# A change to a kernel

A Trainium2 kernel in raw Bass. Each change is traced through the code before it is run; then its result is given, and at the end why.

## The inputs

From the reference program:

~~~python
D_MODEL = 1024
BATCH = 1
SEQ = 256
DEPTH = 1
CHUNK = 64
N_META = 16
Q_BLOCK = 128
ROPE_THETA = 10000.0
NORM_EPS = 1e-6
NEG_INF = -1e30
FOX_HEADS = 8
FOX_HEAD_DIM = 64
DSA_HEADS = 8
Q_RANK = 256
KV_RANK = 128
QK_NOPE_DIM = 64
QK_ROPE_DIM = 32
V_HEAD_DIM = 64
IDX_HEADS = 4
IDX_HEAD_DIM = 64
IDX_ROPE_DIM = 32
IDX_TOPK_MAX = 256
N_EXPERTS = 32
TOP_K = 4
D_EXPERT = D_MODEL
SWIGLU_ALPHA = 1.702
SWIGLU_LIMIT = 7.0
EXPERT_BLOCK = 128
FOX_WIDTH = FOX_HEADS * FOX_HEAD_DIM
DSA_WIDTH = DSA_HEADS * V_HEAD_DIM
IN_SPLITS = (FOX_WIDTH, FOX_WIDTH, FOX_WIDTH, FOX_HEADS, Q_RANK, KV_RANK, QK_ROPE_DIM, IDX_HEAD_DIM, IDX_HEADS, D_MODEL, D_MODEL)
D_IN = sum(IN_SPLITS)
kernel_name = 'hybrid_fox_dsa_moe_meta_layer'
_drawn_inputs = setup_inputs
def setup_inputs(seed: int = 0) -> dict:
    key = jax.random.key(seed)
    ks = jax.random.split(key, 24)
    f32 = jnp.float32
    L = DEPTH
    def nrm(k, shape, scale):
        return jax.random.normal(k, shape, f32) * scale
    def gain(k, shape):
        return 1.0 + 0.02 * jax.random.normal(k, shape, f32)
    return {
        'x': nrm(ks[0], (BATCH, SEQ, D_MODEL), 1.0),
        'meta_tokens': nrm(ks[1], (N_META, D_MODEL), 1.0),
        'norm_mix_g': gain(ks[2], (L, D_MODEL)),
        'w_in': nrm(ks[3], (L, D_MODEL, D_IN), D_MODEL ** -0.5),
        'b_forget': nrm(ks[4], (L, FOX_HEADS), 0.1),
        'q_norm_g': gain(ks[5], (L, Q_RANK)),
        'w_uq': nrm(ks[6], (L, Q_RANK, DSA_HEADS * (QK_NOPE_DIM + QK_ROPE_DIM)), Q_RANK ** -0.5),
        'kv_norm_g': gain(ks[7], (L, KV_RANK)),
        'w_uk': nrm(ks[8], (L, DSA_HEADS, QK_NOPE_DIM, KV_RANK), KV_RANK ** -0.5),
        'w_uv': nrm(ks[9], (L, DSA_HEADS, KV_RANK, V_HEAD_DIM), KV_RANK ** -0.5),
        'w_qidx': nrm(ks[10], (L, Q_RANK, IDX_HEADS * IDX_HEAD_DIM), Q_RANK ** -0.5),
        'kidx_ln_g': gain(ks[11], (L, IDX_HEAD_DIM)),
        'kidx_ln_b': nrm(ks[12], (L, IDX_HEAD_DIM), 0.02),
        'w_branch_a': nrm(ks[13], (L, FOX_WIDTH, D_MODEL), FOX_WIDTH ** -0.5),
        'w_branch_b': nrm(ks[14], (L, DSA_WIDTH, D_MODEL), DSA_WIDTH ** -0.5),
        'w_out': nrm(ks[15], (L, D_MODEL, D_MODEL), D_MODEL ** -0.5),
        'norm_ffn_g': gain(ks[16], (L, D_MODEL)),
        'w_router': nrm(ks[17], (L, D_MODEL, N_EXPERTS), D_MODEL ** -0.5),
        'b_router': nrm(ks[18], (L, N_EXPERTS), 0.01),
        'w_gate_up': nrm(ks[19], (L, N_EXPERTS, D_MODEL, 2 * D_EXPERT), D_MODEL ** -0.5),
        'b_gate_up': nrm(ks[20], (L, N_EXPERTS, 2 * D_EXPERT), 0.01),
        'w_down': nrm(ks[21], (L, N_EXPERTS, D_EXPERT, D_MODEL), D_EXPERT ** -0.5),
        'b_down': nrm(ks[22], (L, N_EXPERTS, D_MODEL), 0.01),
        'norm_final_g': gain(ks[23], (D_MODEL,)),
    }
def setup_inputs(seed=0):
    import zlib
    import numpy as np
    out = dict(_drawn_inputs(seed))
    spreads = {}
    factors = {'kv_norm_g': 3.241, 'b_gate_up': 8.0, 'b_down': 8.0, 'norm_final_g': 2.904}
    for name, (base, spread) in spreads.items():
        noise = np.random.default_rng([zlib.crc32(name.encode()), seed]).standard_normal(out[name].shape)
        drawn = base * np.exp(spread * noise) if base else spread * noise
        out[name] = jnp.asarray(drawn.astype(out[name].dtype))
    for name, factor in factors.items():
        out[name] = (out[name] * factor).astype(out[name].dtype)
    return out
~~~

## The kernel

This version passes the check below. Parts that the changes do not touch are left out, as marked.

~~~python
import concourse.bass as bass
from concourse import mybir
from contextlib import ExitStack
P = 128
D = 1024
SEQ = 256
META = 16
KEYS = META + SEQ
CH = D // P
HEADS = 8
HD = 64
NOPE, ROPE = 64, 32
QK = NOPE + ROPE
QRANK, KVRANK = 256, 128
IH, ID = 4, 64
TOPK_SEL = 64
EXPERTS, TOPK = 32, 4
ARENA = 31800
CAP = 64
PAIRS = EXPERTS // 2
RCOLS = EXPERTS + 2
# ... lines 22 to 26 left out
MID = 8 + QRANK + KVRANK + ROPE + ID + IH
C_GA = C_MID + MID
C_GB = C_GA + D
D_IN = C_GB + D
M_F, M_CQ, M_CKV, M_KR, M_KI, M_IW = 0, 8, 264, 392, 424, 488
TILES = [(P, META), (P, META + P), (META, 0)]
WIDTH = [META + P, META + 2 * P]
K_ID, K_LT, K_ONE, K_FM, K_CM, K_IOTA, K_COS, K_SIN = 0, 128, 256, 384, 656, 928, 992, 1040
K_THR = 1088
# ... lines 36 to 44 stand in the diff
LAST_READ = [("mid", 2)] * 2 + [("ka", 1), ("ka", 3), ("qa", 1), ("qa", 3)] + [("va", 2)] * 2 \
    + [("gate", 2 * m + 1) for m in range(8)] + [("ba", 3)] * 2 + [("bb", 3)] * 2 \
    + [None] * 2 + [("out", 1, 1)] * 2
V_MIX, V_FFN, V_Q, V_KV, V_ROWS = 0, 8, 16, 18, 19
LATENT = 32
def mixer_jobs():
    jobs = ["vec"]
    jobs += [("xT", 0, 0), ("xT", 0, 1), ("mid", 0), ("xT", 1, 0), ("xT", 1, 1), ("mid", 1)]
    jobs += [("xT", 2, 0), ("mid", 2), "vec2"]
    jobs += [("ka", k) for k in range(4)]
# ... lines 55 to 82 left out
def build(nc, x, meta, w_in, b_forget, w_uq, w_uk, w_uv, w_qidx, kln_g, kln_b, w_a, w_b, w_out,
          norm_mix_g, norm_ffn_g, q_norm_g, kv_norm_g, w_router, b_router, w_gu, b_gu, w_dn, b_dn,
# ... lines 85 to 91 left out
    with ctx:
        def sb(name, cols, dt=f32):
            return ctx.enter_context(nc.sbuf_tensor(name, [P, cols], dt))
        def sem(name):
            return ctx.enter_context(nc.semaphore(name))
        ring = sb("ring", NSLOT * SLOT)
        kst = sb("kst", KCOLS)
        h1 = sb("h1", 2 * D)
        vraw = sb("vraw", P)
        vT = sb("vT", V_ROWS)
        biasT = sb("biasT", 16 * EXPERTS)
        wr = sb("wr", CH * EXPERTS)
        bfor = sb("bfor", HEADS)
        klng = sb("klng", ID)
        klnb = sb("klnb", ID)
        brt = sb("brt", EXPERTS)
        st = sb("st", 64)
        rk = sb("rk", 8 * EXPERTS)
        gates = sb("gates", 2 * RCOLS)
        rank = sb("rank", 2 * RCOLS)
        top8 = sb("top8", 16)
        npf = sb("npf", 4)
        npi = sb("npi", 1, i32)
        arena = sb("arena", ARENA)
        at = [0]
        def take(n):
            at[0] += n
            assert at[0] <= ARENA, at[0]
            return arena[:, at[0] - n:at[0]]
        xs = take(3 * D)
# ... lines 122 to 131 left out
        kk = take(3 * 96).rearrange("p (t n) -> p t n", t=3)
        sq = take(3 * 96)
        logf = take(4 * 24)
        gaS = take(CH * SEQ)
        gbS = take(CH * SEQ)
        oaT = take(4 * SEQ).rearrange("p (c k) -> p c k", c=4)
        obT = take(4 * SEQ).rearrange("p (c k) -> p c k", c=4)
        at[0] = tail = max(at[0], 15 * D)
        xnT = take(CH * KEYS).rearrange("p (c k) -> p c k", c=CH)
# ... lines 141 to 146 left out
        pr = take(3 * KEYS)
        sm = take(3 * KEYS)
# ... lines 149 to 156 stand in the diff
        rt = xs[:, 2048:2048 + 1024]
        gaS = gaS.rearrange("p (c k) -> p c k", c=CH)
        gbS = gbS.rearrange("p (c k) -> p c k", c=CH)
        qcat = qcat.rearrange("p (h k) -> p h k", h=HEADS)
        kcat = kcat.rearrange("p (h k) -> p h k", h=HEADS)
# ... lines 162 to 167 stand in the diff
        pT = pT.rearrange("p (b t k) -> p b t k", b=4, t=3)
        logf = logf.rearrange("p (a n) -> p a n", a=4)
        at[0] = 0
        hs = take(2 * D).rearrange("p (t n) -> p t n", t=2)
        hT = take(CH * SEQ).rearrange("p (c k) -> p c k", c=CH)
        xg = take(CH * P).rearrange("p (c j) -> p c j", c=CH)
        braw = arena[0:EXPERTS, at[0]:at[0] + 2 * D]
        gl = take(2 * D).rearrange("p (e n) -> p e n", e=2)
# ... lines 176 to 179 left out
        yr = take(D)
# ... lines 181 to 183 left out
        gfin = take(D)
        bdn = take(D)[0:EXPERTS, :]
        which = take(P)[0:EXPERTS, :]
        fin = gl.rearrange("p e n -> p (e n)").rearrange("p (t n) -> p t n", t=2)
        assert at[0] <= tail
        ident = kst[:, K_ID:K_ID + P]
# ... lines 190 to 197 left out
        psum = ctx.enter_context(nc.psum_tensor("psum", [P, 8 * 512], f32))
        bank = [psum[:, n * 512:(n + 1) * 512] for n in range(8)]
        def banks(a, b):
            return psum[:, a * 512:b * 512]
        s_x = [sem(f"x_tile{t}_loaded") for t in range(3)]
        s_vec = sem("feature_vectors_loaded")
# ... lines 204 to 208 left out
        s_btf = sem("biases_transposed")
        s_bT = sem("biases_in_sbuf")
# ... lines 211 to 218 stand in the diff
        s_clear = sem("pool_cleared")
        s_ss = sem("x_squares_summed")
# ... lines 221 to 246 left out
        s_hs = sem("h_scaled")
        s_half = sem("first_half_of_projection_done")
# ... lines 249 to 258 left out
        s_gl = sem("gate_up_rows_in_sbuf")
# ... lines 260 to 281 left out
        def job_bank(name):
            return bank[JOB[name] % ROT]
# ... lines 284 to 287 left out
        def fill_end(last, name):
            last.then_inc(filled[JOB[name] % ROT], 1)
        def wait_filled(eng, name):
            eng.wait_ge(filled[JOB[name] % ROT], JOB[name] // ROT + 1)
        def empty_end(last, name):
            last.then_inc(emptied[JOB[name] % ROT], 1)
# ... lines 294 to 311 stand in the diff
                wait_filled(sp, LAST_READ[n - NSLOT])
            sp.dma_start(dst, src).then_inc(slot_loaded[n % NSLOT], 16)
        def in_cols(sp, n, col, width):
            load(sp, n, slot(n)[:, 0:CH * width].rearrange("p (c n) -> p c n", c=CH),
                 w_in_v[:, :, col:col + width])
        def in_rows(sp, n, w, row):
            load(sp, n, slot(n).rearrange("p (k n) -> p k n", k=2),
                 w[0, row:row + 2 * P, :].rearrange("(k p) n -> p k n", p=P))
        def vector_rows(eng, dram, row, rows, loaded):
            eng.dma_start(vraw[row:row + rows, :], dram.rearrange("a (c p) -> (a c) p", p=P)).then_inc(loaded, 16)
        @block.sync
        def _(sp):
            sp.dma_start(h1[:, 0:D], x[0, 0:P, :]).then_inc(s_x[0], 16)
            sp.dma_start(kst[:, 0:P], consts[:, 0:P]).then_inc(s_idn, 16)
            in_cols(sp, 0, C_MID, MID // 2)
            sp.dma_start(h1[:, D:2 * D], x[0, P:2 * P, :]).then_inc(s_x[1], 16)
            sp.dma_start(xs[0:META, 2 * D:3 * D], meta).then_inc(s_x[2], 16)
            in_cols(sp, 1, C_MID + MID // 2, MID // 2)
            for k in range(2):
                in_cols(sp, 2 + k, C_KA + 256 * k, 256)
            for k in range(2):
                in_cols(sp, 4 + k, C_QA + 256 * k, 256)
            for k in range(2):
                in_cols(sp, 6 + k, C_VA + 256 * k, 256)
            for k in range(4):
                in_cols(sp, 8 + k, C_GA + 256 * k, 256)
            for k in range(4):
                in_cols(sp, 12 + k, C_GB + 256 * k, 256)
            for k in range(2):
                in_rows(sp, 16 + k, w_a, 256 * k)
            for k in range(2):
                in_rows(sp, 18 + k, w_b, 256 * k)
            for k in range(4):
                in_rows(sp, 20 + k, w_out, 256 * k)
# ... lines 346 to 389 stand in the diff
            n_pass = sp.value_load(npi[0:1, 0:1], min_val=1, max_val=SEQ // CAP)
# ... lines 391 to 397 stand in the diff
                for n in range(2):
                    sp.wait_ge(s_fin, 2 * t + n + 1)
                    col = slice(n * 512, (n + 1) * 512)
                    sp.dma_start(out[0, t * P:(t + 1) * P, col], fin[:, t, col]).then_inc(s_out, 16)
            sp.wait_ge(s_out, 64)
        @block.gpsimd
        def _(pool):
            nc.gpsimd.memset(st[:], 1.0).then_inc(s_clear, 1)
            nc.gpsimd.memset(mid[:, 2, :], 0.0).then_inc(s_clear, 1)
            vector_rows(pool, q_norm_g, LATENT, 2, s_vec2)
            vector_rows(pool, kv_norm_g, LATENT + V_KV - V_Q, 1, s_vec2)
            for dst, src in ((bfor, b_forget), (klng, kln_g), (klnb, kln_b), (brt, b_router)):
                pool.dma_start(dst[:], src.broadcast_to([P, dst.shape[1]])).then_inc(s_late, 16)
            pool.dma_start(kst[:, P:KCOLS], consts[:, P:KCOLS]).then_inc(s_kst, 16)
            pool.dma_start(wuk.rearrange("p (k r) -> p k r", k=4),
                           w_uk[0].rearrange("(k a) n r -> (a n) k r", a=2)).then_inc(s_mixw, 16)
            pool.dma_start(wuv.rearrange("p (h v) -> p h v", h=HEADS),
# ... lines 415 to 422 stand in the diff
            nc.gpsimd.memset(qaT[HD:HD + 1, :, :], 1.0).then_inc(s_clear, 1)
            wait_emptied(pool, "FT")
            for h in range(HEADS):
                pool.dma_start(kaT[HD:HD + 1, h, :], nF[h:h + 1, :]).then_inc(s_nf, 16)
# ... lines 427 to 433 stand in the diff
                sc.wait_ge(s_x[t], 16)
                src = h1[:, t * D:(t + 1) * D] if t < 2 else xs[0:META, 2 * D:3 * D]
                sc.activation(qtok[0:rows, 0, :], src, ACT.Square, accum_out=st[0:rows, t:t + 1]).then_inc(s_ss, 1)
                sc.wait_ge(s_ms, t + 1)
                sc.activation(st[:, 3 + t:4 + t], st[:, 3 + t:4 + t], ACT.Sqrt).then_inc(s_sd, 1)
            def copy_out(name, dst, src):
                wait_filled(sc, name)
                empty_end(sc.activation(dst, src, ACT.Copy), name)
            def strips_out(name, dst, width):
                wait_filled(sc, name)
                for j in range(4):
                    ins = sc.activation(dst[0:META, 2, j * width:(j + 1) * width],
                                        job_bank(name)[32 * j:32 * j + META, 0:width], ACT.Copy)
                empty_end(ins, name)
# ... lines 448 to 455 left out
            sc.activation(e, e, ACT.Exp, scale=-1.0).then_inc(s_ach, 1)
# ... lines 457 to 488 left out
            for n in range(2 * IH):
# ... lines 490 to 494 left out
                ins = sc.activation(rel[:, n % 3, 0:WIDTH[t]], job_bank(name)[:, 0:WIDTH[t]], ACT.Relu,
                                    scale=IH ** -0.5 * ID ** -0.5)
# ... lines 497 to 506 left out
            def output_tile(n):
                sc.wait_ge(s_pv, 4 * n + 4)
                dst = (oaT if n < 2 else obT)[:, :, (n % 2) * P:(n % 2 + 1) * P]
                sc.activation(dst, bank[6 + n % 2].rearrange("p (c k) -> p c k", c=4), ACT.Copy).then_inc(s_on, 1)
            for i, (b, t, h) in enumerate(ITEMS):
# ... lines 512 to 515 left out
                sc.activation(pr[:, i % 3, 0:w], sm[:, i % 3, 0:w], ACT.Exp, scale=-1.0,
                              bias=st[:, 16 + i % 3:17 + i % 3],
                              accum_out=rk[:, i:i + 1]).then_inc(s_exp, 1)
                if i % 2 == 1:
                    name = ("gate", i // 2)
                    dst = (gaS if i < 16 else gbS)[:, i // 2 % CH, :]
                    wait_filled(sc, name)
                    empty_end(sc.activation(dst, job_bank(name)[:, 0:SEQ], ACT.Sigmoid), name)
# ... lines 524 to 526 left out
            sc.dma_start(braw, b_gu[0]).then_inc(s_bias, 16)
            sc.activation(st[:, 60:61], st[:, 61:62], ACT.Sqrt)
            for t in range(2):
                for n in range(2):
                    wait_emptied(sc, ("out", t, n))
                sc.activation(sg.rearrange("p e n -> p (e n)"), h1[:, t * D:(t + 1) * D], ACT.Square,
                              accum_out=st[:, 20 + t:21 + t]).then_inc(s_hss, 1)
# ... lines 534 to 541 stand in the diff
                sc.wait_ge(s_rmx, t + 1)
                sc.activation(rk[:, 64 + 32 * t:96 + 32 * t], rk[:, 32 * t:32 * t + 32], ACT.Exp,
                              bias=st[:, 24 + t:25 + t]).then_inc(s_rex, 1)
            sc.wait_ge(s_btf, 1)
            sc.activation(biasT[:], job_bank(("out", 1, 0)), ACT.Copy).then_inc(s_bT, 1)
            sc.wait_ge(s_np, 1)
            n_pass = sc.value_load(npi[0:1, 0:1], min_val=1, max_val=SEQ // CAP)
            with sc.Fori(0, n_pass) as b:
                with sc.Fori(0, TURNS) as j:
                    turn = sc.snap(b * TURNS + j)
                    for u in range(UNROLL):
                        g = turn * UNROLL + u
                        sc.wait_ge(s_pgf, g + 1)
# ... lines 555 to 561 stand in the diff
                        sc.activation(yr[:, 0:512], bank[2], ACT.Copy).then_inc(s_y, 1)
                        down_done(sc, turn, u)
                        sc.activation(yr[:, 512:D], bank[3], ACT.Copy).then_inc(s_y, 1)
            sc.activation(st[:, 60:61], st[:, 61:62], ACT.Sqrt)
            for t in range(2):
                sc.wait_ge(s_acc[t], n_pass * PAIRS)
                sc.activation(hs[:, t, :], h1[:, t * D:(t + 1) * D], ACT.Square,
# ... lines 569 to 572 left out
        def _(dve):
# ... lines 574 to 579 left out
            def scaled(dst, src, vec, cols):
# ... lines 581 to 589 left out
            def input_scale(t):
                rows = TILES[t][0]
                dve.wait_ge(s_ss, t + 1)
                v.tensor_scalar(st[:, 3 + t:4 + t], st[:, t:t + 1], 1.0 / D, EPS, ALU.mult, ALU.add).then_inc(s_ms, 1)
                dve.wait_ge(s_sd, t + 1)
                link(v.reciprocal(st[:, 3 + t:4 + t], st[:, 3 + t:4 + t]))
                src = h1[:, t * D:(t + 1) * D] if t < 2 else xs[0:META, 2 * D:3 * D]
                v.tensor_scalar(xs[0:rows, t * D:(t + 1) * D], src, st[0:rows, 3 + t:4 + t], None,
                                ALU.mult).then_inc(s_xs, 1)
            def input_features(t):
                rows, col = TILES[t]
                for n in range(2 if t < 2 else 1):
                    name = ("xT", t, n)
                    wait_filled(dve, name)
                    cs = 4 if t < 2 else CH
                    src = job_bank(name)[:, 0:cs * rows].rearrange("p (c k) -> p c k", c=cs)
                    empty_end(scaled(xnT[:, 4 * n:4 * n + cs, col:col + rows], src,
                                     vT[:, V_MIX + 4 * n:V_MIX + 4 * n + cs], [cs, rows]), name)
# ... lines 608 to 614 stand in the diff
                input_scale(t)
                input_features(t)
# ... lines 617 to 622 left out
            wait_filled(dve, "vec2")
            empty_end(v.tensor_copy(vT[:, V_Q:V_ROWS], job_bank("vec2")[:, 0:V_ROWS - V_Q]), "vec2")
            wait_emptied(dve, "vec2")
            ki = mid[:, :, M_KI:M_KI + ID]
            kc = kk[:, :, 0:ID]
# ... lines 628 to 656 left out
            for n, o in enumerate((0, ID)):
                last = rope4(kk[:, :, o:o + 16], kk[:, :, o + 16:o + 32], kk[:, :, o:o + 16],
                             kk[:, :, o + 16:o + 32], cos, sin, tmp3[4 * n:4 * n + 4])
            last.then_inc(s_kk, 1)
# ... lines 661 to 687 left out
            for n in range(2 * IH):
# ... lines 689 to 691 left out
                base = cmask[:, KEYS - w:KEYS] if h == 0 else isc[:, t, 0:w]
# ... lines 693 to 696 left out
            for t in range(2):
                w = WIDTH[t]
                for r in range(TOPK_SEL // 8):
                    src = isc[:, t, 0:w] if r == 0 else wrk[:, t, 0:w]
# ... lines 701 to 705 left out
            for i in range(len(ITEMS) + 2):
                if i < len(ITEMS):
# ... lines 708 to 710 left out
                    scale = (QK if b else HD) ** -0.5
# ... lines 712 to 714 left out
                    ins = v.tensor_tensor_reduce(out=sm[:, i % 3, 0:w], in0=job_bank(("S", i))[:, 0:w],
                                                 in1=mask, scale=-scale, scalar=3e38, op0=ALU.add,
                                                 op1=ALU.min, accum_out=st[:, 16 + i % 3:17 + i % 3])
# ... lines 718 to 725 left out
                if i >= 2:
# ... lines 727 to 731 left out
                    src = job_bank(("PT", k))
# ... lines 733 to 743 left out
            for m in range(4):
                name = ("bb", m)
                wait_filled(dve, name)
                for k in range(2):
                    wait_emptied(dve, ("gate", CH + 2 * m + k))
# ... lines 749 to 769 left out
            def gathered(n):
                for k in range(2):
                    dve.wait_ge(s_gath, n * 2 + (k + 1))
                    scaled(xg[:, 4 * k:4 * k + 4, :], bank[k].rearrange("p (c j) -> p c j", c=4),
                           vT[:, V_FFN + 4 * k:V_FFN + 4 * k + 4], [4, P]).then_inc(s_xg, 1)
            def add_rows(n):
                for t in range(2):
                    dve.wait_ge(s_sc, n * 2 + (t + 1))
                    half = h1[:, t * D:(t + 1) * D]
                    v.tensor_tensor(half, half, banks(4 + 2 * t, 6 + 2 * t), ALU.add).then_inc(s_acc[t], 1)
# ... lines 780 to 788 left out
            def features_out(t, n):
                name = ("hT", t, n)
                wait_filled(dve, name)
                src = job_bank(name).rearrange("p (c k) -> p c k", c=4)
# ... lines 793 to 853 left out
            with dve.Fori(0, n_pass) as b:
                with dve.Fori(0, TURNS) as j:
                    turn = dve.snap(b * TURNS + j)
# ... lines 857 to 862 left out
                    for u in range(UNROLL):
                        g = turn * UNROLL + u
                        pair = j * (2 * UNROLL) + 2 * u
# ... lines 866 to 870 left out
                        gate_pair(bass.ds(pair + 2, 2)).then_inc(s_pick, 1)
                        for e in range(2):
                            rows = banks(6, 8).rearrange("p (m j) -> p m j", m=8)
# ... lines 874 to 890 left out
                    assert step[0] == UNROLL * STEPS
                v.tensor_scalar(rank[:], rank[:], -float(CAP), None, ALU.add).then_inc(s_moe, 1)
                dve.wait_ge(s_moe, (b * TURNS + TURNS) * (UNROLL * STEPS) + (b + 1))
            dve.wait_ge(s_gfin, 16)
            dve.wait_ge(s_fss, 2)
            v.tensor_scalar(st[:, 30:32], st[:, 28:30], 1.0 / D, EPS, ALU.mult, ALU.add).then_inc(s_fms, 1)
            dve.wait_ge(s_fsd, 1)
            link(v.reciprocal(st[:, 30:32], st[:, 30:32]))
            for t in range(2):
                for n in range(2):
                    col = slice(n * 512, (n + 1) * 512)
                    v.scalar_tensor_tensor(fin[:, t, col], h1[:, t * D + n * 512:t * D + (n + 1) * 512],
# ... lines 903 to 905 left out
        def _(pe):
            mm = nc.tensor.matmul
            tr = nc.tensor.transpose
# ... lines 909 to 915 stand in the diff
            for _ in range(WARM_UP):
# ... lines 917 to 923 stand in the diff
                for n in range(2 if t < 2 else 1):
                    name = ("xT", t, n)
                    fill_begin(pe, name)
                    for c in range(4 if t < 2 else CH):
                        ins = tr(job_bank(name)[:, c * rows:(c + 1) * rows],
                                 xs[0:rows, t * D + (4 * n + c) * P:t * D + (4 * n + c + 1) * P],
                                 ident[0:rows, 0:rows])
                    fill_end(ins, name)
            half = MID // 2
            def mid_block(t, s):
                rows, col = TILES[t]
# ... lines 935 to 939 left out
                loaded(s)
                for c in range(CH):
                    ins = mm(job_bank(name)[:, s * half:(s + 1) * half], xnT[:, c, col:col + rows],
# ... lines 943 to 952 left out
            def meta_strips(name, width, weight):
                fill_begin(pe, name)
                chunks = CH if weight(0, 1) is not None else 1
# ... lines 956 to 960 left out
                fill_end(ins, name)
            q = MID // 4
            wait_emptied(pe, ("xT", 2, 0))
            meta_strips(("mid", 2), q, lambda j, c: win(j // 2, half)[:, c, (j % 2) * q:(j % 2 + 1) * q])
            n = V_ROWS - V_Q
            pe.wait_ge(s_vec2, 32)
            fill_begin(pe, "vec2")
            fill_end(tr(job_bank("vec2")[:, 0:n], vraw[LATENT:LATENT + n, :],
                        ident[LATENT:LATENT + n, LATENT:LATENT + n]), "vec2")
            def feature_major(name, s, k, cols, width):
                fill_begin(pe, name)
                loaded(s)
                for c in range(CH):
                    ins = mm(job_bank(name)[:, 0:width], win(s)[:, c, k * P:(k + 1) * P],
                             xnT[:, c, cols:cols + width], start=c == 0, stop=c == CH - 1)
                fill_end(ins, name)
# ... lines 977 to 981 left out
            for c in range(2):
                for t in range(2):
                    ins = tr(job_bank(name)[:, c * SEQ + t * P:c * SEQ + (t + 1) * P],
                             mid[:, t, M_CQ + c * P:M_CQ + (c + 1) * P], ident)
            fill_end(ins, name)
# ... lines 987 to 1036 left out
            def fox_values(t):
                name = ("va", t)
                rows, col = TILES[t]
# ... lines 1040 to 1108 left out
            def values(j):
# ... lines 1110 to 1119 left out
                for k in list(range(t + 1)) + [2]:
                    rows = META if k == 2 else P
# ... lines 1122 to 1126 left out
            def branch_block(kind, m):
                b, src, s0 = (0, oaT, 16) if kind == "ba" else (1, obT, 18)
# ... lines 1129 to 1162 left out
            def project(t, n, c0, c1):
# ... lines 1164 to 1166 left out
                for c in range(c0, c1):
                    if t == 0 and n == 0 and c % 2 == 0:
                        pe.wait_ge(s_mg, c // 2 + 1)
                        loaded(20 + c // 2)
                    w = slot(20 + c // 2).rearrange("p (k n) -> p k n", k=2)[:, c % 2, :]
                    ins = mm(job_bank(name), gaS[:, c, t * P:(t + 1) * P], w[:, n * 512:(n + 1) * 512],
                             start=c == 0, stop=c == CH - 1)
                if c1 == CH:
                    fill_end(ins, name)
                return ins
            def residual_features(t, n):
                name = ("hT", t, n)
                fill_begin(pe, name)
# ... lines 1180 to 1186 stand in the diff
                wrv = wr[:].rearrange("p (c e) -> p c e", c=CH)
                for c in range(4 * n, 4 * n + 4):
                    ins = mm(bank[7 - t][:, 0:EXPERTS], hT[:, c, t * P:(t + 1) * P], wrv[:, c, :],
                             start=c == 0, stop=c == CH - 1)
                if n == 1:
                    ins.then_inc(s_rt, 1)
            def gather(k):
                for c in range(4):
                    for t in range(2):
                        ins = mm(bank[k][:, c * P:(c + 1) * P], hs[:, t, (4 * k + c) * P:(4 * k + c + 1) * P],
                                 pick[:, t, :], start=t == 0, stop=t == 1)
                ins.then_inc(s_gath, 1)
            def gather_first(t, k):
                for c in range(4):
                    ins = mm(bank[k][:, c * P:(c + 1) * P], hs[:, t, (4 * k + c) * P:(4 * k + c + 1) * P],
# ... lines 1202 to 1207 left out
            ins.then_inc(s_half, 1)
# ... lines 1209 to 1216 left out
            pe.wait_ge(s_wr, 16)
            route(0, 0)
            route(0, 1)
            residual_features(1, 0)
# ... lines 1221 to 1228 stand in the diff
            wait_emptied(pe, ("out", 1, 0))
            bias_features(0)
# ... lines 1231 to 1234 left out
            mm(rb[:, 96:160], ones, mk[0].unsqueeze(1).broadcast_to([P, 2, EXPERTS]), start=True,
# ... lines 1236 to 1239 left out
            pe.wait_ge(s_hs, 1)
# ... lines 1241 to 1250 left out
            pe.wait_ge(s_hs, 2)
# ... lines 1252 to 1256 left out
                wait_emptied(pe, last_jobs[n])
            def expert_pair(turn, u):
# ... lines 1259 to 1267 stand in the diff
                        ins = tr(bank[6 + m // 4][:, (m % 4) * P:(m % 4 + 1) * P],
                                 gl[:, e, m * P:(m + 1) * P], ident)
                    ins.then_inc(s_tf, 1)
                for e in range(2):
                    for c in range(CH):
                        if e == 0 and c % 4 == 0:
                            pe.wait_ge(s_xg, g * 2 + (c // 4 + 1))
                        if e == 0 and c == 2:
                            pe.wait_ge(s_pick, g + 1)
                            for t in range(2):
                                ins = tr(bank[0][:, t * P:(t + 1) * P], pickg[:, t, :], ident)
# ... lines 1279 to 1293 stand in the diff
                            for n in range(2):
                                for h in range(2):
# ... lines 1296 to 1301 left out
                features(1)
                gather(1)
# ... lines 1304 to 1318 stand in the diff
                for t in range(2):
# ... lines 1320 to 1326 left out
            with pe.Fori(0, n_pass) as b:
                with pe.Fori(0, TURNS) as j:
                    turn = pe.snap(b * TURNS + j)
                    for u in range(UNROLL):
                        expert_pair(turn, u)
_INS = ['x', 'meta_tokens', 'w_in', 'b_forget', 'w_uq', 'w_uk', 'w_uv', 'w_qidx', 'kidx_ln_g', 'kidx_ln_b',
        'w_branch_a', 'w_branch_b', 'w_out', 'norm_mix_g', 'norm_ffn_g', 'q_norm_g', 'kv_norm_g',
        'w_router', 'b_router', 'w_gate_up', 'b_gate_up', 'w_down', 'b_down', 'norm_final_g']
def _constants(np):
# ... lines 1336 to 1344 left out
    half = ROPE // 2
    inv = (np.float32(10000.0) ** (-np.arange(half, dtype=np.float32) / np.float32(half))).astype(np.float32)
    for t, (rows, col) in enumerate(TILES):
# ... lines 1348 to 1373 left out
~~~

## The check

Each version is built for the chip and then run in the instruction-level simulator with its race detector on. The run must end, and the outputs must be finite and agree with the reference within bounds. A version can fail by a data race, a semaphore race, a deadlock, NaN or inf, wrong values, a read of memory that it has not written, or a refusal by the build. The simulator fills memory that was never written with NaN and refuses most reads of bytes that still belong to an earlier tile.

## Change 1, to the kernel above

~~~diff
--- before.py
+++ after.py
@@ -36,9 +36,14 @@
 KCOLS = 1092
 SLOT = 2048
 NSLOT = 8
-ESLOT = 16
 MIX_LOADS = 24
-PAIR_LOADS = 24
+GU_ROWS = 2
+DN_ROWS = 2 * GU_ROWS
+EWIDTH = GU_ROWS * 2 * D
+ESLOT = 2 * NSLOT * SLOT // EWIDTH
+GU_LOADS = CH // GU_ROWS
+DN_LOADS = CH // DN_ROWS
+PAIR_LOADS = 2 * (GU_LOADS + DN_LOADS)
 UNROLL = 2
 TURNS = PAIRS // UNROLL
 USES = UNROLL * PAIR_LOADS // ESLOT
@@ -149,8 +154,8 @@
         selb = take(2 * KEYS)
         wrk = take(2 * KEYS)
         ukT = take(512)
-        assert at[0] - tail >= (ESLOT - NSLOT) * SLOT
-        more = arena[:, tail:tail + (ESLOT - NSLOT) * SLOT]
+        assert at[0] - tail >= NSLOT * SLOT
+        more = arena[:, tail:tail + NSLOT * SLOT]
         rel = oaT.rearrange("p c k -> p (c k)")[:, 0:3 * KEYS]
         wq = gaS.rearrange("p (c n) -> p c n", c=2)
         qtok = gbS.rearrange("p (t n) -> p t n", t=2)
@@ -162,6 +167,7 @@
         isc = isc.rearrange("p (t k) -> p t k", t=2)
         wrk = wrk.rearrange("p (t k) -> p t k", t=2)
         selb = selb.rearrange("p (t k) -> p t k", t=2)
+        gain = pr[0:GU_LOADS, 0:GU_ROWS * P]
         pr = pr.rearrange("p (t k) -> p t k", t=3)
         sm = sm.rearrange("p (t k) -> p t k", t=3)
         rel = rel.rearrange("p (t k) -> p t k", t=3)
@@ -211,8 +217,9 @@
         s_late = sem("late_vectors_loaded")
         s_wr = sem("router_loaded")
         s_gfin = sem("final_gain_loaded")
-        slot_loaded = [sem(f"slot{n}_loaded") for n in range(ESLOT)]
-        slot_used = [sem(f"slot{n}_used") for n in range(ESLOT)]
+        slot_loaded = [sem(f"slot{n}_loaded") for n in range(NSLOT)]
+        wide_loaded = [sem(f"wide_slot{n}_loaded") for n in range(ESLOT)]
+        wide_used = [sem(f"wide_slot{n}_used") for n in range(ESLOT)]
         last_half = [sem(f"last_chunk_of_expert{e}_loaded") for e in range(2)]
         filled = [sem(f"bank{n}_filled") for n in range(ROT)]
         emptied = [sem(f"bank{n}_emptied") for n in range(ROT)]
@@ -294,18 +301,18 @@
         def wait_emptied(eng, name):
             eng.wait_ge(emptied[JOB[name] % ROT], JOB[name] // ROT + 1)
         def gate_up_done(eng, turn, u, e):
-            k = PAIR_LOADS * u + 8 * e + 7
-            eng.wait_ge(slot_used[place(k)], turn * USES + (k // ESLOT + 1))
+            k = PAIR_LOADS * u + GU_LOADS * e + GU_LOADS - 1
+            eng.wait_ge(wide_used[k % ESLOT], turn * USES + (k // ESLOT + 1))
         def down_done(eng, turn, u):
             k = PAIR_LOADS * u + PAIR_LOADS - 1
-            eng.wait_ge(slot_used[place(k)], turn * USES + (k // ESLOT + 1))
+            eng.wait_ge(wide_used[k % ESLOT], turn * USES + (k // ESLOT + 1))
+        def strided(row, c, j):
+            return row.rearrange("q (b p j) -> q b j p", p=P, j=j)[:, c // j, c % j, :]
         def slot(n):
             return ring[:, (n % NSLOT) * SLOT:(n % NSLOT + 1) * SLOT]
-        def place(k):
-            return (k + NSLOT) % ESLOT
         def eslot(k):
-            n = place(k)
-            return ring[:, n * SLOT:(n + 1) * SLOT] if n < NSLOT else more[:, (n - NSLOT) * SLOT:(n - NSLOT + 1) * SLOT]
+            home, n = divmod(k % ESLOT, ESLOT // 2)
+            return (ring if home else more)[:, n * EWIDTH:(n + 1) * EWIDTH]
         w_in_v = w_in[0].rearrange("(c p) n -> p c n", p=P)
         def load(sp, n, dst, src):
             if n >= NSLOT:
@@ -346,44 +353,50 @@
             def expert_load(j, kk):
                 u, k = divmod(kk, PAIR_LOADS)
                 pair = j * (2 * UNROLL) + 2 * u
-                if k < 16:
-                    src = w_gu[0, bass.ds(pair + k // 8, 1), (k % 8) * P:(k % 8 + 1) * P, :]
-                    sp.dma_start(eslot(kk), src.rearrange("e p n -> p (e n)")).then_inc(slot_loaded[place(kk)], 16)
-                elif k < PAIR_LOADS - 2:
-                    r = 2 * P * ((k - 16) // 2)
-                    src = w_dn[0, bass.ds(pair + k % 2, 1), r:r + 2 * P, :]
-                    sp.dma_start(eslot(kk).rearrange("p (k n) -> p k n", k=2),
-                                 src.rearrange("e (k p) n -> p (e k) n", p=P)).then_inc(slot_loaded[place(kk)], 16)
-                elif k == PAIR_LOADS - 2:
-                    for half in range(2):
-                        for e in range(2):
-                            r = (CH - 2 + half) * P
-                            sp.dma_start(eslot(kk + e)[:, half * D:(half + 1) * D],
-                                         w_dn[0, bass.ds(pair + e, 1), r:r + P, :].rearrange("e p n -> p (e n)")
-                                         ).then_inc(last_half[e] if half else slot_loaded[place(kk + e)], 16)
+                n = kk % ESLOT
+                if k < 2 * GU_LOADS:
+                    r = (k % GU_LOADS) * GU_ROWS * P
+                    src = w_gu[0, bass.ds(pair + k // GU_LOADS, 1), r:r + GU_ROWS * P, :]
+                    sp.dma_start(eslot(kk), src.rearrange("e (p j) n -> p (e j n)", j=GU_ROWS)
+                                 ).then_inc(wide_loaded[n], 16)
+                    return
+                i, e = divmod(k - 2 * GU_LOADS, 2)
+                rows = w_dn[0, bass.ds(pair + e, 1), i * DN_ROWS * P:(i + 1) * DN_ROWS * P, :].rearrange(
+                    "e (p j) n -> p (e j n)", j=DN_ROWS)
+                if i < DN_LOADS - 1:
+                    sp.dma_start(eslot(kk), rows).then_inc(wide_loaded[n], 16)
+                else:
+                    half = EWIDTH // 2
+                    sp.dma_start(eslot(kk)[:, 0:half], rows[:, 0:half]).then_inc(wide_loaded[n], 16)
+                    if e == 1:
+                        expert_tails(pair, kk)
+            def expert_tails(pair, kk):
+                half = EWIDTH // 2
+                for e in range(2):
+                    rows = w_dn[0, bass.ds(pair + e, 1), D - DN_ROWS * P:D, :].rearrange(
+                        "e (p j) n -> p (e j n)", j=DN_ROWS)
+                    sp.dma_start(eslot(kk - 1 + e)[:, half:EWIDTH], rows[:, half:EWIDTH]).then_inc(last_half[e], 16)
             def rest_of_turn(turn, j):
                 for kk in range(ESLOT, UNROLL * PAIR_LOADS):
-                    sp.wait_ge(slot_used[place(kk)], turn * USES + kk // ESLOT)
-                    if kk % PAIR_LOADS == PAIR_LOADS - 2:
-                        continue
-                    if kk % PAIR_LOADS == PAIR_LOADS - 1:
-                        kk -= 1
+                    sp.wait_ge(wide_used[kk % ESLOT], turn * USES + kk // ESLOT)
                     expert_load(j, kk)
             def whole_pass(turn0):
                 with sp.Fori(0, TURNS - 1) as j:
                     rest_of_turn(turn0 + j, j)
                     for kk in range(ESLOT):
-                        sp.wait_ge(slot_used[place(kk)], (turn0 + j) * USES + USES)
+                        sp.wait_ge(wide_used[kk], (turn0 + j) * USES + USES)
                         expert_load(j + 1, kk)
                 rest_of_turn(turn0 + (TURNS - 1), TURNS - 1)
             sp.wait_ge(s_pv, len(ITEMS) // 2)
             for kk in range(ESLOT):
-                if place(kk) < NSLOT:
-                    job = LAST_READ[MIX_LOADS - NSLOT + place(kk)]
-                    if job is None:
-                        sp.wait_ge(s_half, 1)
-                    else:
-                        wait_filled(sp, job)
+                if kk >= ESLOT // 2:
+                    per = EWIDTH // SLOT
+                    for n in range(per * (kk - ESLOT // 2), per * (kk - ESLOT // 2 + 1)):
+                        job = LAST_READ[MIX_LOADS - NSLOT + n]
+                        if job is None:
+                            sp.wait_ge(s_half, 1)
+                        else:
+                            wait_filled(sp, job)
                 expert_load(0, kk)
             whole_pass(0)
             sp.wait_ge(s_np, 1)
@@ -391,7 +404,7 @@
             with sp.If(n_pass > 1):
                 with sp.Fori(1, n_pass) as b:
                     for kk in range(ESLOT):
-                        sp.wait_ge(slot_used[place(kk)], b * (TURNS * USES))
+                        sp.wait_ge(wide_used[kk], b * (TURNS * USES))
                         expert_load(0, kk)
                     whole_pass(b * TURNS)
             for t in range(2):
@@ -415,8 +428,8 @@
                            w_uv[0].rearrange("h r v -> r h v")).then_inc(s_mixw, 16)
             pool.dma_start(wq[:, :, 0:768], w_uq[0].rearrange("(c p) n -> p c n", p=P)).then_inc(s_mixw, 16)
             pool.dma_start(wq[:, :, 768:1024], w_qidx[0].rearrange("(c p) n -> p c n", p=P)).then_inc(s_mixw, 16)
-            pool.dma_start(wr[:].rearrange("p (c e) -> p c e", c=CH),
-                           w_router[0].rearrange("(c p) e -> p c e", p=P)).then_inc(s_wr, 16)
+            pool.dma_start(wr[:].rearrange("p (b n) -> p b n", b=GU_LOADS),
+                           w_router[0].rearrange("(b p j) e -> p b (j e)", p=P, j=GU_ROWS)).then_inc(s_wr, 16)
             for t in range(2):
                 for n in range(2):
                     wait_filled(pool, ("xT", t, n))
@@ -427,7 +440,8 @@
         @block.scalar
         def _(sc):
             vector_rows(sc, norm_mix_g, V_MIX, CH, s_vec)
-            vector_rows(sc, norm_ffn_g, V_FFN, CH, s_vec)
+            sc.dma_start(gain,
+                         norm_ffn_g.rearrange("a (c n) -> (a c) n", c=GU_LOADS)).then_inc(s_vec, 16)
             sc.wait_ge(s_clear, 1)
             sc.activation(st[:, 60:61], st[:, 61:62], ACT.Sqrt)
             for t, (rows, _) in enumerate(TILES):
@@ -534,8 +548,9 @@
                 sc.wait_ge(s_hms, t + 1)
                 sc.activation(st[:, 22 + t:23 + t], st[:, 22 + t:23 + t], ACT.Sqrt).then_inc(s_hsd, 1)
                 sc.wait_ge(s_hri, t + 1)
-                sc.activation(hs[:, t, :], h1[:, t * D:(t + 1) * D], ACT.Copy,
-                              scale=st[:, 22 + t:23 + t]).then_inc(s_hs, 1)
+                sc.activation(hs[:, t, :].rearrange("q (b j p) -> q b j p", p=P, j=GU_ROWS),
+                              h1[:, t * D:(t + 1) * D].rearrange("q (b p j) -> q b j p", p=P, j=GU_ROWS),
+                              ACT.Copy, scale=st[:, 22 + t:23 + t]).then_inc(s_hs, 1)
             sc.dma_start(bdn, b_dn[0]).then_inc(s_bdn, 16)
             sc.dma_start(gfin, norm_final_g.rearrange("(a n) -> a n", a=1).broadcast_to([P, D])).then_inc(s_gfin, 16)
             for t in range(2):
@@ -555,7 +570,10 @@
                         sc.activation(pickgT, bank[0][:, 0:2 * P], ACT.Copy).then_inc(s_pgt, 1)
                         for e in range(2):
                             gate_up_done(sc, turn, u, e)
-                            sc.activation(gl[:, e, :], banks(2 + 2 * e, 4 + 2 * e), ACT.Copy).then_inc(s_gl, 1)
+                            sc.activation(gl[:, e, :].rearrange("q (b j p) -> q b j p", p=P, j=DN_ROWS),
+                                          banks(2 + 2 * e, 4 + 2 * e)
+                                          .rearrange("q (b p j) -> q b j p", p=P, j=DN_ROWS),
+                                          ACT.Copy).then_inc(s_gl, 1)
                             sc.wait_ge(s_glu, g * 2 + (e + 1))
                             sc.activation(sg[:, e, :], glu[:, e, :], ACT.Sigmoid, scale=1.702).then_inc(s_sig, 1)
                         sc.wait_ge(s_dn0, g + 1)
@@ -608,7 +626,9 @@
             dve.wait_ge(s_clear, 1)
             input_scale(0)
             wait_filled(dve, "vec")
-            empty_end(v.tensor_copy(vT[:, 0:V_Q], job_bank("vec")[:, 0:V_Q]), "vec")
+            v.tensor_copy(vT[:, V_FFN:V_Q].rearrange("p (b j) -> p b j", j=GU_ROWS),
+                          job_bank("vec")[:, V_FFN:V_Q].rearrange("p (j b) -> p b j", j=GU_ROWS))
+            empty_end(v.tensor_copy(vT[:, 0:V_FFN], job_bank("vec")[:, 0:V_FFN]), "vec")
             wait_emptied(dve, "vec")
             input_features(0)
             for t in (1, 2):
@@ -909,7 +929,7 @@
             def loaded(n):
                 pe.wait_ge(slot_loaded[n % NSLOT], 16 * (n // NSLOT + 1))
             def used(last, n):
-                last.then_inc(slot_used[place(n)], 1)
+                last.then_inc(wide_used[n % ESLOT], 1)
             def win(n, width=256):
                 return slot(n)[:, 0:CH * width].rearrange("p (c n) -> p c n", c=CH)
             pe.wait_ge(s_clear, 2)
@@ -917,7 +937,12 @@
                 mm(bank[7][:, 0:MID], mid[:, 2, 0:P], mid[:, 2, :], start=True, stop=True)
             pe.wait_ge(s_idn, 16)
             pe.wait_ge(s_vec, 32)
-            fill_end(tr(job_bank("vec")[:, 0:V_Q], vraw[0:V_Q, :], ident[0:V_Q, 0:V_Q]), "vec")
+            tr(job_bank("vec")[:, 0:V_FFN], vraw[0:V_FFN, :], ident[0:V_FFN, 0:V_FFN])
+            ffn = gain.rearrange("q (p j) -> q j p", j=GU_ROWS)
+            for j in range(GU_ROWS):
+                ins = tr(job_bank("vec")[:, V_FFN + j * GU_LOADS:V_FFN + (j + 1) * GU_LOADS], ffn[:, j, :],
+                         ident[0:GU_LOADS, 0:GU_LOADS])
+            fill_end(ins, "vec")
             def input_rows(t):
                 rows = TILES[t][0]
                 pe.wait_ge(s_xs, t + 1)
@@ -1180,7 +1205,7 @@
                 wait_emptied(pe, ("out", t, n))
                 for c in range(4):
                     ins = tr(job_bank(name)[:, c * P:(c + 1) * P],
-                             h1[:, t * D + (4 * n + c) * P:t * D + (4 * n + c + 1) * P], ident)
+                             strided(h1[:, t * D:(t + 1) * D], 4 * n + c, GU_ROWS), ident)
                 fill_end(ins, name)
             def route(t, n):
                 wait_emptied(pe, ("hT", t, n))
@@ -1221,8 +1246,9 @@
             project(1, 1, 6, 8)
             def bias_features(m0):
                 for m in range(m0, m0 + 8):
-                    ins = tr(job_bank(("out", 1, 0))[:, m * EXPERTS:(m + 1) * EXPERTS], braw[:, m * P:(m + 1) * P],
-                             ident[0:EXPERTS, 0:EXPERTS])
+                    h, c = divmod(m, CH)
+                    ins = tr(job_bank(("out", 1, 0))[:, m * EXPERTS:(m + 1) * EXPERTS],
+                             strided(braw[:, h * D:(h + 1) * D], c, DN_ROWS), ident[0:EXPERTS, 0:EXPERTS])
                 return ins
             last_jobs = {JOB[name] % ROT: name for name in JOBS[-ROT:]}
             pe.wait_ge(s_bias, 16)
@@ -1259,9 +1285,7 @@
                 g = turn * UNROLL + u
                 base = PAIR_LOADS * u
                 def arrived(k):
-                    n = place(base + k)
-                    before = MIX_LOADS // NSLOT if n < NSLOT else 0
-                    pe.wait_ge(slot_loaded[n], turn * (16 * USES) + 16 * (before + (base + k) // ESLOT + 1))
+                    pe.wait_ge(wide_loaded[(base + k) % ESLOT], turn * (16 * USES) + 16 * ((base + k) // ESLOT + 1))
                 def features(e):
                     pe.wait_ge(s_gl, g * 2 + (e + 1))
                     for m in range(CH):
@@ -1279,15 +1303,17 @@
                             ins.then_inc(s_pgf, 1)
                         if e == 1 and c == 0:
                             pe.wait_ge(s_pick, g + 2)
-                        k = 8 * e + c
-                        arrived(k)
+                        k, j = GU_LOADS * e + c // GU_ROWS, c % GU_ROWS
+                        if j == 0:
+                            arrived(k)
                         for n in range(2):
                             for h in range(2):
                                 ins = mm(bank[2 + 2 * e + n][h * CAP:(h + 1) * CAP, :],
                                          xg[:, c, e * CAP:(e + 1) * CAP],
-                                         eslot(base + k)[:, h * D + n * 512:h * D + (n + 1) * 512],
+                                         eslot(base + k)[:, (2 * j + h) * D + n * 512:(2 * j + h) * D + (n + 1) * 512],
                                          start=c == 0, stop=c == CH - 1)
-                        used(ins, base + k)
+                        if j == GU_ROWS - 1:
+                            used(ins, base + k)
                         if e == 1 and c == 1:
                             features(0)
                         if e == 1 and c == 2:
@@ -1304,15 +1330,16 @@
                 pe.wait_ge(s_act, g * 2 + 2)
                 for c, n in [(c, n) for c in range(CH) for n in range(2)]:
                     for e in range(2):
-                        k = 16 + 2 * (c // 2) + e
-                        if c % 2 == 0 and n == 0:
+                        i, j = divmod(c, DN_ROWS)
+                        k = 2 * GU_LOADS + 2 * i + e
+                        if j == 0 and n == 0:
                             arrived(k)
-                        if c == CH - 1 and n == 0:
+                        if c == CH - DN_ROWS // 2 and n == 0:
                             pe.wait_ge(last_half[e], g * 16 + 16)
                         ins = mm(bank[2 + n][e * CAP:(e + 1) * CAP, :], act[:, e, c * CAP:(c + 1) * CAP],
-                                 eslot(base + k)[:, (c % 2) * D + n * 512:(c % 2) * D + (n + 1) * 512],
+                                 eslot(base + k)[:, j * D + n * 512:j * D + (n + 1) * 512],
                                  start=False, stop=c == CH - 1)
-                        if c % 2 and n:
+                        if j == DN_ROWS - 1 and n:
                             used(ins, base + k)
                     if c == CH - 1 and n == 0:
                         ins.then_inc(s_dn0, 1)
~~~

### Trace

1. The hunks in order.
 - Constants: `GU_ROWS`=2, `DN_ROWS`=4, `EWIDTH`=4096, `ESLOT`=2·8·2048/4096=8, `GU_LOADS`=4, `DN_LOADS`=2, `PAIR_LOADS`=12, `USES`=2·12/8=3.
 - Arena: `more` stays 16384 columns; `gain` is a new alias of `pr`, rows 0..3, columns 0..255.
 - Semaphores: `slot_loaded` shrinks to 8, `slot_used` goes, and `wide_loaded` and `wide_used` (8 each) arrive.
 - Helpers: `gate_up_done`, `down_done`, `strided`, `eslot`; `place` goes.
 - Sync: `expert_load`, `expert_tails`, `rest_of_turn`, `whole_pass`, the first loads and the later-pass loads.
 - Gpsimd: the `wr` row order. Scalar: the `gain` load, the `hs` permutation, the `gl` permutation.
 - Vector: the `vT` copy split in two.
 - PE: `used`, the `vec` transposes, `residual_features`, `bias_features`, `arrived`, gate/up and down indexing.

2. Slot geometry. `divmod(k % ESLOT, ESLOT // 2)` gives home 0 for k%8 in 0..3 and home 1 for 4..7. `n*EWIDTH` reaches 3·4096+4096=16384, which is exactly `more` and exactly the 8·2048 columns of `ring`. No slot overruns.

3. Does an early expert load overwrite live mixer data? kk=0..3 go to `more` after `sp.wait_ge(s_pv, len(ITEMS) // 2)`, the same bytes under the same wait as before. For kk=4..7, `per`=2 and n runs 0,1 / 2,3 / 4,5 / 6,7. `LAST_READ` has 2+4+2+8+2+2+2+2=24 entries, so indices 16..23 are `ba`, `ba`, `bb`, `bb`, None, None, `out`, `out`. kk=4 covers ring columns 0..4095, old slots 0 and 1, holding mixer loads 16 and 17. kk=6 waits `s_half` for loads 20 and 21. Both halves of every wide slot are waited for.

4. Semaphore counts over a turn. There are 24 loads on 8 slots, three each, so `wide_loaded` rises 48 a turn, matching `turn * (16 * USES)`. Slot 2 in turn 0 takes kk=2, 10, 18; `arrived` waits 16, 32, 48. The split load kk=10 raises `wide_loaded[2]` only with its first half; its tail raises `last_half[0]`.
 `rest_of_turn` waits `wide_used[kk % ESLOT]` ≥ 3·turn+kk//8: kk=10 needs 1, kk=18 needs 2, and the next turn's kk=2 needs 3. In a middle turn 4, kk=10 needs 13 and the earlier uses give 12+1. The last turn, 7, runs only `rest_of_turn`, and the following pass waits b·24 = b·8·3. The values agree.

5. Can a wait be met by a mixture of two DMAs? A second load of a slot is issued only after `wide_used` for the former use, and PE issues `used` after `arrived`. For the tails, kk=11 issues both (`kk - 1 + e` gives 10 and 11). The next pair is issued at kk=23, after kk=18 and 19 waited the second use of slots 2 and 3. Those uses follow `pe.wait_ge(last_half[e], g * 16 + 16)` on PE, so at most one tail per expert is in flight. The Trainium skill's DMA page demands the full 16 and one semaphore per in-flight slot; both hold.

6. Does PE raise `used` exactly once per load? Gate/up: k=4e+c//2, raised when j==1, on the last matmul of c=1,3,5,7: eight. Down: k=8+2i+e, raised when j==3 and n==1, at c=3 and c=7: four. Total 12. Each `used` is on the last reader of its slot: for down, n=1 follows n=0.

7. Do other waiters still name the right use? `gate_up_done`: u=0 gives k=3 and 7, slots 3 and 7, first use; u=1 gives k=15, slot 7 second use, and k=19, slot 3 third use. These match loads whose last matmul is c=7 of that expert. `down_done`: k=11 is slot 3 second use, k=23 is slot 7 third use, both the c=7, n=1, e=1 matmul. `s_dn0` still rides on n=0.

8. Deadlock? Loads are issued in the order 0..11 and PE consumes 0..7, then 8, 9, 10, 11, then the tails. kk=8 needs slot 0's use, made at c=1 of e=0. `features(0)` at e=1, c=1 needs `s_gl`, whose scalar wait is slot 3 use 1, already raised by then. The tails are issued right after kk=11's first half, and PE needs them at c=6. No cycle arises from the printed lines.

9. Feature order for gate/up. `hs` becomes `hs[q, b*256+j*128+p]` = scaled `h1[q, b*256+2p+j]`; `gather` chunk c=2b+j thus puts feature 256b+2p+j on partition p. The weight load takes rows `r`+2p+j to column j·2048+n, and the operand is `(2 * j + h) * D + n*512` with chunk k=c//2=b. These agree. The DMA view merges (e j n) with e of size 1 and j, n contiguous: 4096 floats a partition, as wide as the slot.

10. Norm gain. `gain[q, 2p+j]` = g[256q+2p+j]. The transposes of `ffn[:, j, :]`, [4,128], write bank columns 8+4j+b. The copy maps source (j b) to destination (b j), so `vT[8+2b+j]` on partition p is g[256b+2p+j]. `gathered` and `features_out` index by chunk, so this fits. Rows 8..15 of `vraw` are no longer loaded; does anything read them? The printed transpose is now `vraw[0:V_FFN, :]` and `vec2` reads from row 32. Closed.

11. Lifetime of `gain`. It is taken from `pr` before the 3-D rearrange, so the shape [4,256] is right. The write counts on `s_vec`, and PE waits for the sum of both DMAs, 32. The first printed writer of `pr` afterwards is the softmax Exp at `ITEMS`; the scalar engine has by then waited on many banks PE filled after `vec`, including `copy_out` and `strips_out` jobs. PE order covers the read.

12. The uncounted copy. The first `v.tensor_copy` into `vT[:, V_FFN:V_Q]` has no increment; only the second has `empty_end`. Is its write ordered with the later `scaled` reads, and its PSUM read with the bank's refill? `wait_emptied(dve, "vec")` follows the second copy, and the Trainium skill's TensorE page gives VectorE a strict FIFO; the VectorE page says that a semaphore or one intervening op removes the stale read. Here there is both an intervening op and a wait on a later completion, before any read. The two copies write disjoint columns and both start at partition 0. Closed.

13. Router. `wr[p, b*64+j*32+e]` holds row 256b+2p+j, so `wrv[:, c, :]` is chunk c=2b+j. `residual_features` transposes `strided(..., 4n+c, 2)`, the same features. j and e are contiguous in the source, so the merge is legal. The sum changes only in rounding order.

14. Hidden order. `gl[q, b*512+j*128+p]` takes PSUM column 512b+4p+j; two banks, b being the bank. Reading fp32 at a step of 4 words is element-aligned and legal for ScalarE. `features` chunk m=4b+j then carries hidden 512b+4p+j. `bias_features`: m gives h=m//8, c=m%8, and `strided(..., c, 4)` picks 512(c//4)+4p+c%4; gate and up halves stay apart. Down rows are 512i+4p+j at column j·1024, with c=4i+j. The tail holds columns 2048..4095, j=2,3, needed from c=6, where the wait stands. For i=1 the start `D - DN_ROWS * P`=512 agrees.

15. Operand legality. The rearranged activations use three free dims; the Trainium skill's SBUF page describes a 4-D operand layout. Strided transposes keep partition as dim 0 and start at partition 0. Down bias uses output features, not hidden ones, so it needs no permutation. The left-out lines (for example 1320 to 1326) cannot be checked for the removed names.

16. Forecast: every permuted index pairs with its weight, gain and bias, and every count closes. The riskiest new access is the tail half of the last down slots, closed by `pe.wait_ge(last_half[e], g * 16 + 16)` at c=6. Next is the uncounted `vT` copy, closed by `wait_emptied(dve, "vec")`. A pass is expected.

Verdict before the run: it passes the check (chance of passing: 87 in 100).

### Result

The version passed the check. It also gave the right result on a Trainium2 chip.

## Why change 1 passed

A near version failed with a data race:

~~~text
PsumBankConflict: PSUM bank conflict (core 0): PE WRITE(psum) and the earlier PE WRITE(psum) both use PSUM bank 0, partitions 0-31, and nothing orders them: the earlier instruction is PE instruction #4 and engine PE is only synchronized with PE instructions through #0. PSUM collision: two Tensor Engine matmuls from different row tiles (stationary operands at SBUF partitions 0 and 64, tiling mode 32x128) write the same PSUM bank quadrant (partitions 0-127 and 0-127) without ordering. The PE array runs different row tiles of one tiling mode concurrently; on trn2 this is NRT error 1004 (PSUM_COLLISION) at 4 or more fp32 columns per matmul and silently wrong sums at 1-2 columns.
[cut]
~~~

From that version to this one (the hunks that bear on the fault; 3 others are left out):

~~~diff
--- before.py
+++ after.py
@@ -53,5 +53,4 @@
 V_MIX, V_FFN, V_Q, V_KV, V_ROWS = 0, 8, 16, 18, 19
 LATENT = 32
-FFN_AT = 64
 def mixer_jobs():
     jobs = ["vec"]
@@ -169,4 +168,5 @@
         wrk = wrk.rearrange("p (t k) -> p t k", t=2)
         selb = selb.rearrange("p (t k) -> p t k", t=2)
+        gain = pr[0:GU_LOADS, 0:GU_ROWS * P]
         pr = pr.rearrange("p (t k) -> p t k", t=3)
         sm = sm.rearrange("p (t k) -> p t k", t=3)
@@ -441,5 +441,5 @@
         def _(sc):
             vector_rows(sc, norm_mix_g, V_MIX, CH, s_vec)
-            sc.dma_start(vraw[FFN_AT:FFN_AT + GU_LOADS, :],
+            sc.dma_start(gain,
                          norm_ffn_g.rearrange("a (c n) -> (a c) n", c=GU_LOADS)).then_inc(s_vec, 16)
             sc.wait_ge(s_clear, 1)
@@ -938,9 +938,9 @@
             pe.wait_ge(s_idn, 16)
             pe.wait_ge(s_vec, 32)
-            tr(job_bank("vec")[:, 0:V_FFN], vraw[0:V_FFN, 0:P], ident[0:V_FFN, 0:V_FFN])
-            ffn = vraw[FFN_AT:FFN_AT + GU_LOADS, :].rearrange("q (p j) -> q j p", j=GU_ROWS)
+            tr(job_bank("vec")[:, 0:V_FFN], vraw[0:V_FFN, :], ident[0:V_FFN, 0:V_FFN])
+            ffn = gain.rearrange("q (p j) -> q j p", j=GU_ROWS)
             for j in range(GU_ROWS):
                 ins = tr(job_bank("vec")[:, V_FFN + j * GU_LOADS:V_FFN + (j + 1) * GU_LOADS], ffn[:, j, :],
-                         ident[FFN_AT:FFN_AT + GU_LOADS, FFN_AT:FFN_AT + GU_LOADS])
+                         ident[0:GU_LOADS, 0:GU_LOADS])
             fill_end(ins, "vec")
             def input_rows(t):
~~~

The change turns the single `vec` transpose of `vraw[0:V_Q, :]` into three PE writes to one PSUM bank, with no semaphore between them. The deciding rule is on the Trainium skill's PSUM page, and the message repeats it: TensorE writes from different row tiles of one tiling mode may not touch one bank quadrant unordered. Issue order on PE does not help there.

In the passing version `gain = pr[0:GU_LOADS, 0:GU_ROWS * P]` begins at partition 0, so `ffn[:, j, :]` and `ident[0:GU_LOADS, 0:GU_LOADS]` share a row tile with `vraw[0:V_FFN, :]`.

The near version put the gain at `vraw[FFN_AT:FFN_AT + GU_LOADS, :]` with `FFN_AT = 64`. Its first transpose read partition 0 and the next partition 64, both into `job_bank("vec")`, which is bank 0 because `vec` is job 0. That fits the message's bank 0 and stationary operands at partitions 0 and 64. The message does not quote the lines, so the pair is likely rather than named. The 8-column and 4-column outputs meet the stated 4-column threshold for error 1004. The kernel before the change had only one transpose into that fill.

The trace in hindsight. The forecast was right. Steps 9, 10, 13 and 14 decided it by pairing every permuted index, with steps 3 to 8 closing the loads and counts. Step 15 recorded the protecting fact, "start at partition 0", but only as operand legality; no step asked whether the three `vec` transposes share a row tile in one bank, and step 16 ranked other accesses as riskiest. The pass settles the doubt about removed names in left-out lines (step 15), since the program built and ran. Step 11 rested on printed writers of `pr` only.

To carry over. When one transpose into a PSUM bank is split into several with no wait between them, check that all their stationary operands start in the same row tile; PE issue order does not protect writes from different row tiles of one tiling mode to one bank quadrant.
